# A change to a kernel

A Trainium2 kernel in Tile for eight cores. Each change is traced through the code before it is run; then its result is given, and at the end why.

## The inputs

From the reference program:

~~~python
D_MODEL = 1024
BATCH = 1
SEQ = 1024
DEPTH = 1
ATT_HEADS = 8
HEAD_DIM = 64
ATT_WIDTH = ATT_HEADS * HEAD_DIM
CONV_GROUPS = 8
CONV_WIDTH = D_MODEL - ATT_WIDTH
CONV_K = 3
IDX_HEADS = 8
IDX_DIM = 64
INDEX_TOPK_MAX = 256
Q_BLOCK = 128
ROPE_THETA = 10000.0
D_FF = -(-8 * D_MODEL // (3 * 256)) * 256
DEEPNORM_ALPHA = (2 * DEPTH) ** 0.25
DEEPNORM_BETA = (8 * DEPTH) ** -0.25
NORM_EPS = 1e-5
IN_SPLIT_SIZES = (ATT_WIDTH, ATT_WIDTH, ATT_WIDTH, IDX_HEADS * IDX_DIM, IDX_DIM, IDX_HEADS,
                  CONV_WIDTH, CONV_WIDTH, CONV_WIDTH)
IN_COLS = sum(IN_SPLIT_SIZES)
kernel_name = "hymba_conv_dsa_deepnorm_layer"
_drawn_inputs = setup_float32
def setup_float32(seed: int = 0) -> dict:
    key = jax.random.key(0)
    ks = jax.random.split(key, 12)
    f32 = jnp.float32
    x = jax.random.normal(ks[0], (BATCH, SEQ, D_MODEL), f32)
    w_in = jax.random.normal(ks[1], (DEPTH, D_MODEL, IN_COLS), f32) * D_MODEL ** -0.5
    conv_w = jax.random.normal(ks[2], (DEPTH, CONV_K, CONV_WIDTH), f32) * CONV_K ** -0.5
    mix_norm_g = 1.0 + 0.02 * jax.random.normal(ks[3], (DEPTH, D_MODEL), f32)
    w_out = jax.random.normal(ks[4], (DEPTH, D_MODEL, D_MODEL), f32) * (D_MODEL ** -0.5 * DEEPNORM_BETA)
    ln1_g = 1.0 + 0.02 * jax.random.normal(ks[5], (DEPTH, D_MODEL), f32)
    ln1_b = 0.02 * jax.random.normal(ks[6], (DEPTH, D_MODEL), f32)
    w_gate_up = jax.random.normal(ks[7], (DEPTH, D_MODEL, 2 * D_FF), f32) * D_MODEL ** -0.5
    w_down = jax.random.normal(ks[8], (DEPTH, D_FF, D_MODEL), f32) * (D_FF ** -0.5 * DEEPNORM_BETA)
    ln2_g = 1.0 + 0.02 * jax.random.normal(ks[9], (DEPTH, D_MODEL), f32)
    ln2_b = 0.02 * jax.random.normal(ks[10], (DEPTH, D_MODEL), f32)
    return {"x": x, "w_in": w_in, "conv_w": conv_w, "mix_norm_g": mix_norm_g, "w_out": w_out,
            "ln1_g": ln1_g, "ln1_b": ln1_b, "w_gate_up": w_gate_up, "w_down": w_down,
            "ln2_g": ln2_g, "ln2_b": ln2_b}
def setup_float32(seed=0):
    import zlib
    import numpy as np
    out = dict(_drawn_inputs(seed))
    spreads = {}
    factors = {}
    for name, (base, spread) in spreads.items():
        noise = np.random.default_rng([zlib.crc32(name.encode()), seed]).standard_normal(out[name].shape)
        drawn = base * np.exp(spread * noise) if base else spread * noise
        out[name] = __import__('jax').numpy.asarray(drawn.astype(out[name].dtype))
    for name, factor in factors.items():
        out[name] = (out[name] * factor).astype(out[name].dtype)
    return out
def setup_inputs():
    return {k: jnp.asarray(v).astype(jnp.bfloat16) for k, v in setup_float32(0).items()}
~~~

## The kernel

This version passes the check below. Lines that stand in the diff are not repeated here, as marked.

~~~python
# ... lines 1 to 4 stand in the diff
from concourse import dve_ops
F32 = mybir.dt.float32
BF = mybir.dt.bfloat16
F16 = mybir.dt.float16
ALU = mybir.AluOpType
ACTF = mybir.ActivationFunctionType
AX = mybir.AxisListType
P = 128
D = 1024
S = 1024
NC_ = 8
# ... lines 16 to 22 stand in the diff
    nc = tc.nc
    pid = nc.partition_id()
    groups = [list(range(8))]
# ... lines 26 to 42 stand in the diff
        wr = es.enter_context(tc.tile_pool(name="wr", bufs=1))
        wk = es.enter_context(tc.tile_pool(name="wk", bufs=2))
        KB = 1024
        R = [0, 24 * KB, 48 * KB, 72 * KB, 96 * KB, 120 * KB]
        def W(shape, dt, name, off):
            return wr.tile(shape, dt, name=name, offset=off)
        def G(tag, name, bufs=1):
            return wk.tile([P, 1024], F32, tag=tag, name=name, bufs=bufs)
        ps = es.enter_context(tc.tile_pool(name="ps", bufs=2, space=bass.MemoryType.PSUM))
        def T(shape, dt, name):
            return cpool.tile(shape, dt, name=name)
        def PB(dt=F32):
# ... lines 55 to 115 stand in the diff
            nc.vector.tensor_tensor(a[:], src, cb, op=ALU.mult)
            sl = sinb[:, 0:32].unsqueeze(1).to_broadcast([P, H, 32])
# ... lines 118 to 144 stand in the diff
        for j in range(4):
# ... lines 146 to 167 stand in the diff
        rope(qr[:], pq2[:, 0:512].rearrange("p (h d) -> p h d", h=8), 8)
        ptq = PT([P, 4, P], BF)
        for j in range(4):
# ... lines 171 to 181 stand in the diff
            for n in range(2):
                nc.tensor.matmul(pd[:, n * 512:(n + 1) * 512], lhsT=qiT[b0:b0 + 64, h // 2, :],
                                 rhs=kiA[b0:b0 + 64, 4 * n:4 * n + 4, :], start=True, stop=True)
            rl = wk.tile([P, S], F16, tag="b2", bufs=4, name="rl")
            if h % 2 == 0:
                nc.scalar.activation(rl[:], pd[:], ACTF.Relu, scale=1.0 / 64)
            else:
                nc.vector.tensor_scalar(rl[:], pd[:], 0.0, 1.0 / 64, op0=ALU.max, op1=ALU.mult)
            for n in range(2):
# ... lines 191 to 204 stand in the diff
            pc = PT([P, 512], F32)
            for (o, w0, c0, n) in ((0, 512, 0, 130), (130, 1024, 0, 130), (260, 0, 2, 128)):
# ... lines 207 to 339 stand in the diff
            for (o, w) in ((0, wgt[i]), (512, wut[i])):
                for k in range(8):
                    nc.tensor.matmul(pgu[:, o:o + cn], lhsT=x1T[:, k, :], rhs=w[:, k, :], start=(k == 0), stop=(k == 7))
            sg = wk.tile([P, 512], BF, tag="sg", name="sg")
            nc.scalar.activation(sg[:, 0:cn], pgu[:, 0:cn], ACTF.Silu)
            hh = wk.tile([P, 512], BF, tag="hh", name="hh")
            nc.vector.tensor_tensor(hh[:, 0:cn], sg[:, 0:cn], pgu[:, 512:512 + cn], op=ALU.mult)
            m = cn // P
            pth = PT([P, 4, P], BF)
# ... lines 349 to 366 stand in the diff
            cc.remote_dma_broadcast_einops(oA[:], o1[:], remote_sem=recv, repeat="R p f -> S p R f")
            cc.wait_inc(recv, 16, acquire=[oA[:]])
        for r in range(8):
            nc.sync.dma_start(out[0][r * P:(r + 1) * P, :], oA[:, r, :])
~~~

## The check

Each version is built for the chip and then run in the instruction-level simulator with its race detector on. The run must end, and the outputs must be finite and agree with the reference within bounds. A version can fail by a data race, a semaphore race, a deadlock, NaN or inf, wrong values, a read of memory that it has not written, or a refusal by the build. The simulator fills memory that was never written with NaN and refuses most reads of bytes that still belong to an earlier tile. Tile gives a tile its slot at its first write; tiles of one tag take their slots in the order in which the code first writes them, while other ready work may be reordered; a deadlock over slots is found when the kernel is built. The race detector takes semaphore waits and drains, with what follows from them, as order. Queue order serves between TensorE's matmuls and transposes, except in the row-tile case below; on another engine it does not order a compute instruction's write after an earlier compute instruction's read, whatever the distance. It also counts as data races, when nothing orders them, two engines on one PSUM bank and 32-partition quadrant, reads included; two matmuls from different row tiles of one tiling mode into one bank and quadrant; and two Pool instructions in which different Q7 cores both read or both write the same 16 partitions, the cores being counted from each operand's start partition. A wait on an engine's compute instruction covers its earlier compute instructions. Most reads of SBUF or PSUM bytes last written under another tensor's name are refused, padding included.

## Change 1, to the kernel above

~~~diff
--- before.py
+++ after.py
@@ -1,4 +1,5 @@
 import numpy as np
+from statistics import NormalDist
 import concourse.bass as bass
 from concourse import mybir
 from concourse.masks import make_identity
@@ -16,7 +17,9 @@
 DFF = 2816
 ALPHA = 2.0 ** 0.25
 EPS = 1e-5
+A2 = ALPHA * ALPHA
 BIG = -1.0e30
+TOPK = 256
 def input_shard_spec():
     return {}
 def kernel(tc, ins, outs):
@@ -26,17 +29,28 @@
     inv = 1.0 / (10000.0 ** (np.arange(0, 64, 2, dtype=np.float32) / 64.0))
     ang = np.arange(S, dtype=np.float32)[:, None] * inv[None, :].astype(np.float32)
     cos, sin = np.cos(ang), np.sin(ang)
-    tab_np = np.zeros((S, 130), np.float32)
+    TW = 136
+    tab_np = np.zeros((S, TW), np.float32)
     tab_np[:, 0:32] = cos
     tab_np[:, 32:64] = cos
     tab_np[:, 64:96] = -sin
     tab_np[:, 96:128] = sin
+    nkeys = np.arange(1, S + 1)
     tab_np[:, 128] = np.arange(S)
     tab_np[:, 129] = (np.arange(S) >= 128).astype(np.float32)
+    nd = NormalDist()
+    for i in range(256, S):
+        tab_np[i, 130] = 0.93 * nd.inv_cdf(1.0 - min(TOPK / (i + 1), 0.999))
+    spread = np.interp(nkeys, [256, 264, 270, 300, 330], [4.0, 2.0, 1.6, 1.0, 1.0])
+    tab_np[:, 131] = 0.22 * spread
+    tab_np[:, 132] = 0.07 * spread
+    tab_np[:, 133] = np.where(np.arange(S) < TOPK, -1.0e29, 3.0e38)
+    tab_np[:, 134] = np.minimum(TOPK, nkeys)
     tab_d = nc.inline_tensor(tab_np, name="ropetab")
     x = ins["x"]
     w_in, w_out, w_gu, w_dn = ins["w_in"], ins["w_out"], ins["w_gate_up"], ins["w_down"]
     out = outs[0]
+    SYNC = mybir.DependencyInfo(mybir.DependencyClass.Sync, mybir.DependencyReason.DATA)
     from contextlib import ExitStack
     with ExitStack() as es:
         cpool = es.enter_context(tc.tile_pool(name="c", bufs=1))
@@ -55,61 +69,58 @@
             return ps.tile([P, 1024], F32, tag="big", bufs=2, name="pbig")
         def PT(shape, dt):
             return ps.tile(shape, dt, tag="t", bufs=2, name="pt")
+        def ACC(name):
+            return ps.tile([P, 1024], F32, tag="acc", bufs=1, name=name)
         def B2(name):
             return wk.tile([P, 1024], BF, tag="b2", bufs=4, name=name)
-        tab = T([P, 130], F32, "tab")
-        nc.gpsimd.dma_start(tab[:], tab_d[bass.ds(pid * P, P), :])
-        x_sb = W([P, D], BF, "x_sb", R[2] + 16 * KB)
+        def tiny(name):
+            return wk.tile([P, 1], F32, tag="ty", bufs=8, name=name)
+        wv = w_in[0].rearrange("(t p) c -> p t c", p=P)
+        x_sb = W([P, D], BF, "x_sb", R[2] + 17 * KB)
         nc.sync.dma_start(x_sb[:], x[0][bass.ds(pid * P, P), :])
-        xh = W([2, D], BF, "xh", R[2] + 22 * KB)
-        nc.gpsimd.dma_start(xh[:], x[0][bass.ds((pid * P + 1022) % 1024, 2), :])
+        w_idx = W([P, 8, 584], BF, "w_idx", R[5])
+        nc.sync.dma_start(w_idx[:, 0:4, :], wv[:, 0:4, 1536:2120])
+        nc.sync.dma_start(w_idx[:, 4:8, :], wv[:, 4:8, 1536:2120])
+        tab = T([P, TW], F32, "tab")
+        nc.scalar.dma_start(tab[:], tab_d[bass.ds(pid * P, P), :])
+        xh = B2("xh")
+        nc.scalar.dma_start(xh[0:2, :], x[0][bass.ds((pid * P + 1022) % 1024, 2), :])
         sm = T([36, P], BF, "sm")
-        nc.gpsimd.dma_start(sm[0:8, :], ins["mix_norm_g"][0].rearrange("(t p) -> t p", p=P))
-        nc.gpsimd.dma_start(sm[8:16, :], ins["ln1_g"][0].rearrange("(t p) -> t p", p=P))
-        nc.gpsimd.dma_start(sm[16:24, :], ins["ln1_b"][0].rearrange("(t p) -> t p", p=P))
-        nc.gpsimd.dma_start(sm[24:36, :], ins["conv_w"][0].rearrange("k (t p) -> (k t) p", p=P))
-        def bcast(n):
-            t = B2(n)
-            nc.gpsimd.dma_start(t[:], ins[n][0].partition_broadcast(P))
-            return t
-        wv = w_in[0].rearrange("(t p) c -> p t c", p=P)
-        w_idx = W([P, 8, 584], BF, "w_idx", R[5])
+        nc.scalar.dma_start(sm[0:8, :], ins["mix_norm_g"][0].rearrange("(t p) -> t p", p=P))
+        nc.scalar.dma_start(sm[8:16, :], ins["ln1_g"][0].rearrange("(t p) -> t p", p=P))
+        nc.scalar.dma_start(sm[16:24, :], ins["ln1_b"][0].rearrange("(t p) -> t p", p=P))
+        nc.scalar.dma_start(sm[24:36, :], ins["conv_w"][0].rearrange("k (t p) -> (k t) p", p=P))
         w_k = W([P, 8, 512], BF, "w_k", R[3])
         w_v = W([P, 8, 512], BF, "w_v", R[3] + 8 * KB)
         w_q = W([P, 8, 512], BF, "w_q", R[3] + 16 * KB)
         w_cv = W([P, 8, 1536], BF, "w_cv", R[4])
-        nc.sync.dma_start(w_idx[:], wv[:, :, 1536:2120])
         nc.sync.dma_start(w_k[:], wv[:, :, 512:1024])
         nc.sync.dma_start(w_v[:], wv[:, :, 1024:1536])
-        nc.sync.dma_start(w_q[:], wv[:, :, 0:512])
-        nc.sync.dma_start(w_cv[:], wv[:, :, 2120:3656])
-        w_o = T([P, 8, D], BF, "w_o")
-        nc.sync.dma_start(w_o[:], w_out[0].rearrange("(t p) c -> p t c", p=P))
+        dma_q = nc.sync.dma_start(w_q[:], wv[:, :, 0:512])
         ident = T([P, P], BF, "ident")
         make_identity(nc, ident[:])
         ident16 = T([P, P], F16, "ident16")
         nc.vector.tensor_copy(ident16[:], ident[:])
+        ones = T([P, 1], BF, "ones")
+        nc.vector.memset(ones[:], 1.0)
+        mhalf = T([P, 1], F32, "mhalf")
+        nc.vector.memset(mhalf[:], -0.5)
+        phalf = T([P, 1], F32, "phalf")
+        nc.vector.memset(phalf[:], 0.5)
+        zeros = T([P, 260], BF, "zeros")
+        nc.gpsimd.memset(zeros[:], 0.0)
         xT = T([P, 8, 130], BF, "xT")
         pt = PT([P, 8, P], BF)
         for k in range(8):
             nc.tensor.transpose(pt[:, k, :], x_sb[:, k * P:(k + 1) * P], ident[:])
-        nc.vector.tensor_copy(xT[:, :, 2:130], pt[:])
-        pt = PT([P, 8, 2], BF)
-        for k in range(8):
-            nc.tensor.transpose(pt[:, k, :], xh[:, k * P:(k + 1) * P], ident[0:2, 0:2])
-        nc.vector.tensor_scalar(xT[:, :, 0:2], pt[:], tab[:, 129:130], None, op0=ALU.mult)
-        smT = T([P, 36], F32, "smT")
-        pt = PT([P, 36], BF)
-        nc.tensor.transpose(pt[:], sm[:], ident[0:36, 0:36])
-        nc.vector.tensor_copy(smT[:], pt[:])
-        g_mix, l1g, l1b = smT[:, 0:8], smT[:, 8:16], smT[:, 16:24]
+        nc.vector.tensor_copy(xT[:, 0:4, 2:130], pt[:, 0:4, :])
+        nc.scalar.copy(xT[:, 4:8, 2:130], pt[:, 4:8, :])
         def proj(dst, w, n):
             for k in range(8):
                 nc.tensor.matmul(dst, lhsT=xT[:, k, 2:130], rhs=w[:, k, :] if n is None else w[:, k, n[0]:n[1]],
                                  start=(k == 0), stop=(k == 7))
         cosb, sinb = tab[:, 0:64], tab[:, 64:128]
-        def rope(dst, src, H, eng=None):
-            e = eng or nc.vector
+        def rope(dst, src, H):
             a = wk.tile([P, H, 64], F32, tag="rt" if H == 8 else "rs", bufs=2, name="ra")
             b = wk.tile([P, H, 64], F32, tag="rt" if H == 8 else "rs", bufs=2, name="rb")
             cb = cosb.unsqueeze(1).to_broadcast([P, H, 64])
@@ -118,27 +129,31 @@
             sh = sinb[:, 32:64].unsqueeze(1).to_broadcast([P, H, 32])
             nc.vector.tensor_tensor(b[:, :, 0:32], src[:, :, 32:64], sl, op=ALU.mult)
             nc.vector.tensor_tensor(b[:, :, 32:64], src[:, :, 0:32], sh, op=ALU.mult)
-            nc.gpsimd.tensor_tensor(dst, a[:], b[:], op=ALU.add)
+            if H == 1:
+                nc.vector.tensor_tensor(dst, a[:], b[:], op=ALU.add)
+            else:
+                nc.gpsimd.tensor_tensor(dst, a[:], b[:], op=ALU.add)
         pq = PB()
+        proj(pq[:, 512:584], w_idx, (512, 584))
         proj(pq[:, 0:512], w_idx, (0, 512))
-        proj(pq[:, 512:584], w_idx, (512, 584))
         kid = T([P, 2, 64], F16, "kid")
         rope(kid[:, 0:1, :], pq[:, 512:576].rearrange("p (h d) -> p h d", h=1), 1)
-        nc.gpsimd.tensor_copy(kid[:, 1, :], kid[:, 0, :])
+        nc.vector.tensor_copy(kid[:, 1, :], kid[:, 0, :])
         ptk = PT([P, P], F16)
         nc.tensor.transpose(ptk[:], kid[:].rearrange("p h d -> p (h d)"), ident16[:])
         kiT = T([P, P], F16, "kiT")
-        nc.vector.tensor_copy(kiT[:], ptk[:])
+        ki_ev = nc.vector.tensor_copy(kiT[:], ptk[:])
         kiA = W([P, 8, P], F16, "kiA", R[5] + 9 * KB + 512)
         with tc.collective(replica_groups=groups, shared_outs=[kiA[:]], sems=1) as cc:
             (recv,) = cc.sems
             cc.remote_dma_broadcast_einops(kiA[:], kiT[:], remote_sem=recv, repeat="R p f -> S p R f")
             cc.wait_inc(recv, 16, acquire=[kiA[:]])
+        tc.add_manual_dep(dma_q.ins, ki_ev.ins.name, SYNC)
         qi = wk.tile([P, 8, 64], F16, tag="kq", bufs=2, name="qi")
         rope(qi[:], pq[:, 0:512].rearrange("p (h d) -> p h d", h=8), 8)
         wi = T([P, 8], F32, "wi")
         nc.vector.tensor_copy(wi[:], pq[:, 576:584])
-        diag = W([P, 8, P], F16, "diag", R[2] + 20 * KB)
+        diag = W([P, 8, P], F16, "diag", R[2] + 21 * KB + 512)
         for h in range(8):
             nc.gpsimd.tensor_scalar(diag[:, h, :], ident16[:], wi[:, h:h + 1], None, op0=ALU.mult)
         ptq = PT([P, 4, P], F16)
@@ -146,22 +161,67 @@
             nc.tensor.transpose(ptq[:, j, :], qi[:, 2 * j:2 * j + 2, :].rearrange("p h d -> p (h d)"), ident16[:])
         qiT = T([P, 4, P], F16, "qiT")
         nc.vector.tensor_copy(qiT[:], ptq[:])
+        VW = 520
+        KW = 512 + VW
         pkv = PB()
         proj(pkv[:, 0:512], w_k, None)
         proj(pkv[:, 512:1024], w_v, None)
-        kv = W([P, 1024], BF, "kv", R[2] + 18 * KB)
-        nc.scalar.copy(kv[:, 512:1024], pkv[:, 512:1024])
+        kv = W([P, KW], BF, "kv", R[2] + 19 * KB)
+        kvv = kv[:, 512:KW].rearrange("p (h d) -> p h d", h=8)
+        nc.gpsimd.memset(kvv[:, :, 64:65], 1.0)
+        nc.scalar.copy(kvv[:, :, 0:64], pkv[:, 512:1024].rearrange("p (h d) -> p h d", h=8))
         kr = wk.tile([P, 8, 64], BF, tag="kq", bufs=2, name="kr")
         rope(kr[:], pkv[:, 0:512].rearrange("p (h d) -> p h d", h=8), 8)
         ptq = PT([P, 4, P], BF)
         for j in range(4):
             nc.tensor.transpose(ptq[:, j, :], kr[:, 2 * j:2 * j + 2, :].rearrange("p h d -> p (h d)"), ident[:])
-        nc.scalar.copy(kv[:, 0:512], ptq[:].rearrange("p a b -> p (a b)"))
-        kvA = W([P, 8, 1024], BF, "kvA", R[2])
+        kv_ev = nc.scalar.copy(kv[:, 0:512], ptq[:].rearrange("p a b -> p (a b)"))
+        kvA = W([P, 8, KW], BF, "kvA", R[2])
         with tc.collective(replica_groups=groups, shared_outs=[kvA[:]], sems=1) as cc:
             (recv,) = cc.sems
             cc.remote_dma_broadcast_einops(kvA[:], kv[:], remote_sem=recv, repeat="R p f -> S p R f")
             cc.wait_inc(recv, 16, acquire=[kvA[:]])
+        dma_cv = nc.sync.dma_start(w_cv[:], wv[:, :, 2120:3656])
+        tc.add_manual_dep(dma_cv.ins, kv_ev.ins.name, SYNC)
+        w_o = T([P, 8, D], BF, "w_o")
+        nc.sync.dma_start(w_o[:], w_out[0].rearrange("(t p) c -> p t c", p=P))
+        g2 = T([P, D], BF, "g2")
+        b2 = T([P, D], BF, "b2_")
+        nc.sync.dma_start(g2[:], ins["ln2_g"][0].partition_broadcast(P))
+        nc.sync.dma_start(b2[:], ins["ln2_b"][0].partition_broadcast(P))
+        wg = w_gu[0].rearrange("(t p) c -> p t c", p=P)
+        wd = w_dn[0].rearrange("(t p) c -> p t c", p=P)
+        chunks = [(0, 512, R[0]), (512, 512, R[1]), (1024, 512, R[4]), (1536, 256, R[5]), (1792, 512, R[3]), (2304, 512, R[2])]
+        wgt, wut, wdt = [], [], []
+        def load_chunk(i):
+            c0, cn, off = chunks[i]
+            b = cn * 16
+            g_ = W([P, 8, cn], BF, f"wg{i}", off)
+            u_ = W([P, 8, cn], BF, f"wu{i}", off + b)
+            d_ = W([P, cn // P, D], BF, f"wd{i}", off + 2 * b)
+            nc.sync.dma_start(g_[:], wg[:, :, c0:c0 + cn])
+            nc.sync.dma_start(u_[:], wg[:, :, DFF + c0:DFF + c0 + cn])
+            nc.sync.dma_start(d_[:], wd[:, c0 // P:(c0 + cn) // P, :])
+            wgt.append(g_); wut.append(u_); wdt.append(d_)
+        load_chunk(0)
+        load_chunk(1)
+        pt = PT([P, 8, 2], BF)
+        for k in range(8):
+            nc.tensor.transpose(pt[:, k, :], xh[0:2, k * P:(k + 1) * P], ident[0:2, 0:2])
+        nc.vector.tensor_scalar(xT[:, :, 0:2], pt[:], tab[:, 129:130], None, op0=ALU.mult)
+        smT = T([P, 36], F32, "smT")
+        pt = PT([P, 36], BF)
+        nc.tensor.transpose(pt[:], sm[:], ident[0:36, 0:36])
+        nc.vector.tensor_copy(smT[:], pt[:])
+        g_mix, l1g, l1b = smT[:, 0:8], smT[:, 8:16], smT[:, 16:24]
+        iot = G("lm", "iot", 2)
+        nc.gpsimd.iota(iot[:], pattern=[[1, S]], base=0, channel_multiplier=0, allow_small_or_imprecise_dtypes=True)
+        caus = G("lm", "caus", 2)
+        nc.gpsimd.tensor_scalar(caus[:], iot[:], tab[:, 128:129], BIG, op0=ALU.is_gt, op1=ALU.mult)
+        iot41 = T([P, 41], F32, "iot41")
+        nc.gpsimd.tensor_copy(iot41[:], iot[:, 0:41])
+        nc.gpsimd.tensor_scalar(iot[:], iot[:], -1.0e-30, None, op0=ALU.mult)
+        nc.gpsimd.tensor_tensor(caus[:], caus[:], iot[:], op=ALU.add)
         pq2 = PB()
         proj(pq2[:, 0:512], w_q, None)
         qr = wk.tile([P, 8, 64], BF, tag="kq", bufs=2, name="qr")
@@ -171,11 +231,7 @@
             nc.tensor.transpose(ptq[:, j, :], qr[:, 2 * j:2 * j + 2, :].rearrange("p h d -> p (h d)"), ident[:])
         qT = T([P, 4, P], BF, "qT")
         nc.scalar.copy(qT[:], ptq[:])
-        iot = G("lm", "iot", 2)
-        nc.gpsimd.iota(iot[:], pattern=[[1, S]], base=0, channel_multiplier=0, allow_small_or_imprecise_dtypes=True)
-        caus = wk.tile([P, S], BF, tag="cs", bufs=1, name="caus")
-        nc.gpsimd.tensor_scalar(caus[:], iot[:], tab[:, 128:129], BIG, op0=ALU.is_gt, op1=ALU.mult)
-        sc = ps.tile([P, 1024], F32, tag="acc", bufs=1, name="sc")
+        sc = ACC("sc")
         for h in range(8):
             b0 = 64 * (h % 2)
             pd = PB()
@@ -191,14 +247,74 @@
                 nc.tensor.matmul(sc[:, n * 512:(n + 1) * 512], lhsT=diag[:, h, :], rhs=rl[:, n * 512:(n + 1) * 512],
                                  start=(h == 0), stop=(h == 7))
         s = G("s", "s")
+        bst = T([P, 2, 6], F32, "bst")
+        bmv = T([P, 2], F32, "bmv")
+        for n in range(2):
+            nc.vector.bn_stats(bst[:, n, :], sc[:, n * 512:(n + 1) * 512])
+        nc.vector.bn_aggr(bmv[:], bst[:].rearrange("p a b -> p (a b)"))
+        sd = T([P, 1], F32, "sd")
+        nc.gpsimd.tensor_tensor(sd[:], bmv[:, 1:2], phalf[:], op=ALU.pow)
         nc.vector.tensor_tensor(s[:], sc[:], caus[:], op=ALU.add)
-        m8 = T([P, 8], F32, "m8")
-        for r in range(32):
-            nc.vector.max(m8[:], s[:])
-            nc.vector.match_replace(s[:], m8[:], s[:], -3.0e38)
-        mb = wk.tile([P, S], BF, tag="mb", bufs=1, name="mb")
-        nc.vector.tensor_scalar(mb[:], s[:], -2.0e38, BIG, op0=ALU.is_gt, op1=ALU.mult)
-        nc.vector.tensor_tensor(mb[:], mb[:], caus[:], op=ALU.add)
+        thr = tiny("thr")
+        nc.vector.scalar_tensor_tensor(thr[:], sd[:], tab[:, 130:131], bmv[:, 0:1], op0=ALU.mult, op1=ALU.add)
+        AIM = 240.0
+        for it in range(2):
+            dd = tiny("dd")
+            nc.vector.tensor_tensor(dd[:], sd[:], tab[:, 131 + it:132 + it], op=ALU.mult)
+            nhi = tiny("nhi")
+            nc.vector.scalar_tensor_tensor(nhi[:], thr[:], -1.0, dd[:], op0=ALU.mult, op1=ALU.subtract)
+            sg = tiny("sg")
+            jk = B2("jk")
+            nc.scalar.activation(jk[:], s[:], ACTF.Sign, bias=nhi[:], accum_out=sg[:])
+            tlo = tiny("tlo")
+            nc.vector.tensor_tensor(tlo[:], thr[:], dd[:], op=ALU.subtract)
+            ca = tiny("ca")
+            jk2 = B2("jk2")
+            nc.vector.tensor_scalar(jk2[:], s[:], tlo[:], -509.5, op0=ALU.is_ge, op1=ALU.add, accum_out=ca[:])
+            dif = tiny("dif")
+            nc.vector.scalar_tensor_tensor(dif[:], sg[:], -0.5, ca[:], op0=ALU.mult, op1=ALU.add)
+            num = tiny("num")
+            nc.vector.scalar_tensor_tensor(num[:], sg[:], 0.5, ca[:], op0=ALU.mult, op1=ALU.add)
+            nc.vector.reciprocal(dif[:], dif[:])
+            nc.vector.scalar_tensor_tensor(num[:], num[:], 1021.5 - 2 * AIM, dif[:], op0=ALU.add, op1=ALU.mult)
+            nc.vector.tensor_scalar(num[:], num[:], 1.5, -1.5, op0=ALU.min, op1=ALU.max)
+            t2 = tiny("thr2")
+            nc.vector.scalar_tensor_tensor(t2[:], num[:], dd[:], thr[:], op0=ALU.mult, op1=ALU.add)
+            thr = t2
+        vals = T([P, 41], F32, "vals")
+        nc.gpsimd.tensor_copy(vals[:, 0:1], thr[:])
+        cnt = tiny("cnt")
+        mge = B2("mge")
+        nc.vector.tensor_scalar(mge[:], s[:], thr[:], -256.0, op0=ALU.is_ge, op1=ALU.add, accum_out=cnt[:])
+        cand = G("lm", "cand", 2)
+        nc.vector.scalar_tensor_tensor(cand[:], mge[:], -2.0 ** 101, s[:], op0=ALU.mult, op1=ALU.add)
+        need = tiny("need")
+        nc.vector.tensor_scalar(need[:], cnt[:], -1.0, None, op0=ALU.mult)
+        red = T([P, 16, 8], F32, "red")
+        cg = cand[:].rearrange("p (a b) -> p b a", b=16)
+        for g in range(16):
+            nc.vector.max(red[:, g, :], cg[:, g, :])
+        red2 = red[:].rearrange("p a b -> p (a b)")
+        for r in range(5):
+            m8 = vals[:, 1 + 8 * r:9 + 8 * r]
+            nc.vector.max(m8, red2)
+            if r < 4:
+                nc.vector.match_replace(red2, m8, red2, -3.0e38)
+        v = tiny("v")
+        jk3 = T([P, 41], F32, "jk3")
+        nc.vector.scalar_tensor_tensor(jk3[:], iot41[:], need[:], vals[:], op0=ALU.is_equal, op1=ALU.mult, accum_out=v[:])
+        nc.vector.tensor_tensor(v[:], v[:], tab[:, 133:134], op=ALU.min)
+        m01 = wk.tile([P, S], BF, tag="mb", bufs=1, name="m01")
+        nsel = T([P, 1], F32, "nsel")
+        nc.vector.tensor_scalar(m01[:], s[:], v[:], 0.0, op0=ALU.is_ge, op1=ALU.add, accum_out=nsel[:])
+        pT = W([P, 8, 8, P], BF, "pT", R[3])
+        for r in range(8):
+            pl = PB()
+            for h in range(8):
+                b0 = 64 * (h % 2)
+                nc.tensor.matmul(pl[:, h * P:(h + 1) * P], lhsT=kvA[b0:b0 + 64, r, (h // 2) * P:(h // 2 + 1) * P],
+                                 rhs=qT[b0:b0 + 64, h // 2, :], start=True, stop=True)
+            nc.scalar.activation(pT[:, r, :, :].rearrange("p h q -> p (h q)"), pl[:], ACTF.Exp, scale=0.125)
         cT = T([P, 4, P], BF, "cT")
         sqc = T([P, 4, P], BF, "sqc")
         for t in range(4):
@@ -207,133 +323,173 @@
                 for k in range(8):
                     nc.tensor.matmul(pc[:, o:o + n], lhsT=w_cv[:, k, w0 + t * P:w0 + (t + 1) * P],
                                      rhs=xT[:, k, c0:130], start=(k == 0), stop=(k == 7))
+            pcs = wk.tile([P, 388], F32, tag="pcs", bufs=1, name="pcs")
+            nc.scalar.copy(pcs[:], pc[:, 0:388])
             u = wk.tile([P, 130], F32, tag="u", name="u")
-            gc = wk.tile([P, 130], F32, tag="gc", name="gc")
-            nc.scalar.copy(gc[:], pc[:, 0:130])
-            nc.vector.tensor_tensor(u[:], gc[:], pc[:, 130:260], op=ALU.mult)
+            nc.gpsimd.tensor_tensor(u[:], pcs[:, 0:130], pcs[:, 130:260], op=ALU.mult)
             y = wk.tile([P, P], F32, tag="cy", name="cy")
-            nc.vector.tensor_scalar(y[:], u[:, 0:128], smT[:, 24 + t:25 + t], None, op0=ALU.mult)
-            nc.vector.scalar_tensor_tensor(y[:], u[:, 1:129], smT[:, 28 + t:29 + t], y[:], op0=ALU.mult, op1=ALU.add)
-            nc.vector.scalar_tensor_tensor(y[:], u[:, 2:130], smT[:, 32 + t:33 + t], y[:], op0=ALU.mult, op1=ALU.add)
-            nc.vector.tensor_tensor(y[:], y[:], pc[:, 260:388], op=ALU.mult)
+            y2 = wk.tile([P, P], F32, tag="cy2", bufs=1, name="cy2")
+            nc.gpsimd.tensor_scalar(y[:], u[:, 0:128], smT[:, 24 + t:25 + t], None, op0=ALU.mult)
+            nc.gpsimd.tensor_scalar(y2[:], u[:, 1:129], smT[:, 28 + t:29 + t], None, op0=ALU.mult)
+            nc.gpsimd.tensor_tensor(y[:], y[:], y2[:], op=ALU.add)
+            nc.gpsimd.tensor_scalar(y2[:], u[:, 2:130], smT[:, 32 + t:33 + t], None, op0=ALU.mult)
+            nc.gpsimd.tensor_tensor(y[:], y[:], y2[:], op=ALU.add)
+            nc.gpsimd.tensor_tensor(y[:], y[:], pcs[:, 260:388], op=ALU.mult)
             nc.gpsimd.tensor_tensor(sqc[:, t, :], y[:], y[:], op=ALU.mult)
             nc.gpsimd.tensor_scalar(cT[:, t, :], y[:], g_mix[:, 4 + t:5 + t], None, op0=ALU.mult)
-        ones = T([P, 1], BF, "ones")
-        nc.vector.memset(ones[:], 1.0)
-        mhalf = T([P, 1], F32, "mhalf")
-        nc.vector.memset(mhalf[:], -0.5)
         def rpow(dst, src, scale, eps):
-            tmp = wk.tile([P, 1], F32, tag="rp", name="rp")
+            tmp = tiny("rp")
             nc.vector.tensor_scalar(tmp[:], src, scale, eps, op0=ALU.mult, op1=ALU.add)
             nc.gpsimd.tensor_tensor(dst, tmp[:], mhalf[:], op=ALU.pow)
         pss = PT([P, 1], F32)
         for t in range(4):
             nc.tensor.matmul(pss[:], lhsT=sqc[:, t, :], rhs=ones[:], start=(t == 0), stop=(t == 3))
         rc = T([P, 1], F32, "rc")
-        rpow(rc[:], pss[:], 1.0 / 512, EPS)
+        rpow(rc[:], pss[:], A2 / 512, A2 * EPS)
         pc2 = PB()
         for n in range(2):
             for t in range(4):
                 nc.tensor.matmul(pc2[:, n * 512:(n + 1) * 512], lhsT=cT[:, t, :], rhs=w_o[:, 4 + t, n * 512:(n + 1) * 512],
                                  start=(t == 0), stop=(t == 3))
-        z = G("z", "z")
-        xa = G("lm", "xa", 2)
-        nc.scalar.mul(xa[:], x_sb[:], ALPHA)
-        nc.vector.scalar_tensor_tensor(z[:], pc2[:], rc[:], xa[:], op0=ALU.mult, op1=ALU.add)
-        pa = ps.tile([P, 1024], F32, tag="acc", bufs=1, name="pa")
-        mx = T([P, 8], F32, "mx")
-        nb = T([P, 8], F32, "nb")
-        sums = T([P, 8], F32, "sums")
-        for h in range(8):
-            b0 = 64 * (h % 2)
-            j = h // 2
-            pl = PB()
+        zc = T([P, D], BF, "zc")
+        nc.scalar.activation(zc[:], pc2[:], ACTF.Copy, scale=rc[:])
+        load_chunk(2)
+        load_chunk(3)
+        an = T([P, 8, 64], F32, "an")
+        an2 = an[:].rearrange("p h d -> p (h d)")
+        x1T = T([P, 8, P], BF, "x1T")
+        def pw_start():
+            pw = PB()
             for n in range(2):
-                nc.tensor.matmul(pl[:, n * 512:(n + 1) * 512], lhsT=qT[b0:b0 + 64, j, :],
-                                 rhs=kvA[b0:b0 + 64, 4 * n:4 * n + 4, j * P:(j + 1) * P], start=True, stop=True)
-            lm = G("lm", "lm", 2)
-            nc.vector.custom_op(dve_ops.TENSOR_TENSOR_REDUCE_ADD_MAX, out=lm[:], in0=pl[:], in1=mb[:], s0=-3.0e38, s1=1.0,
-                                accum_out=mx[:, h:h + 1])
-            nc.vector.tensor_scalar(nb[:, h:h + 1], mx[:, h:h + 1], -0.125, None, op0=ALU.mult)
-            pr = wk.tile([P, S], BF, tag="b2", bufs=4, name="pr")
-            nc.scalar.activation(pr[:], lm[:], ACTF.Exp, bias=nb[:, h:h + 1], scale=0.125, accum_out=sums[:, h:h + 1])
-            ptp = PT([P, 8, P], BF)
+                nc.tensor.matmul(pw[:, n * 512:(n + 1) * 512], lhsT=ident[:], rhs=x_sb[:, n * 512:(n + 1) * 512], start=True, stop=False)
+                nc.tensor.matmul(pw[:, n * 512:(n + 1) * 512], lhsT=ident[:], rhs=zc[:, n * 512:(n + 1) * 512], start=False, stop=False)
+            return pw
+        def mixer_tail(pw):
+            sqa = wk.tile([P, 512], F32, tag="rt", bufs=2, name="sqa")
+            ssa = tiny("ssa")
+            nc.vector.scalar_tensor_tensor(sqa[:], an2, 1.0, an2, op0=ALU.mult, op1=ALU.mult, accum_out=ssa[:])
+            ra = tiny("ra_")
+            rpow(ra[:], ssa[:], A2 / 512, A2 * EPS)
+            ab = B2("ab")
+            nc.vector.tensor_scalar(ab[:, 0:512], an2, ra[:], None, op0=ALU.mult)
+            pta = PT([P, 4, P], BF)
+            for j in range(4):
+                nc.tensor.transpose(pta[:, j, :], ab[:, j * P:(j + 1) * P], ident[:])
+            aT = wk.tile([P, 4, P], BF, tag="kq", bufs=2, name="aT")
+            for j in range(4):
+                if j % 2 == 0:
+                    nc.vector.tensor_scalar(aT[:, j, :], pta[:, j, :], g_mix[:, j:j + 1], None, op0=ALU.mult)
+                else:
+                    nc.scalar.activation(aT[:, j, :], pta[:, j, :], ACTF.Copy, scale=g_mix[:, j:j + 1])
+            for n in range(2):
+                for t in range(4):
+                    nc.tensor.matmul(pw[:, n * 512:(n + 1) * 512], lhsT=aT[:, t, :], rhs=w_o[:, t, n * 512:(n + 1) * 512],
+                                     start=False, stop=(t == 3))
+            mv, rstd = ln_stats(pw, EPS / A2)
+            xn = B2("xn")
+            nc.vector.tensor_scalar(xn[:], pw[:], mv[:, 0:1], rstd[:], op0=ALU.subtract, op1=ALU.mult)
+            ptx = PT([P, 8, P], BF)
             for k in range(8):
-                nc.tensor.transpose(ptp[:, k, :], pr[:, k * P:(k + 1) * P], ident[:])
-            pT = wk.tile([P, 8, P], BF, tag="b2", bufs=4, name="pT")
-            if h % 2 == 0:
-                nc.scalar.copy(pT[:], ptp[:])
-            else:
-                nc.vector.tensor_copy(pT[:], ptp[:])
+                nc.tensor.transpose(ptx[:, k, :], xn[:, k * P:(k + 1) * P], ident[:])
             for k in range(8):
-                nc.tensor.matmul(pa[:, h * 64:(h + 1) * 64], lhsT=pT[:, k, :], rhs=kvA[:, k, 512 + h * 64:512 + (h + 1) * 64],
-                                 start=(k == 0), stop=(k == 7))
+                if k % 2 == 0:
+                    nc.vector.tensor_scalar(x1T[:, k, :], ptx[:, k, :], l1g[:, k:k + 1], l1b[:, k:k + 1], op0=ALU.mult, op1=ALU.add)
+                else:
+                    nc.scalar.activation(x1T[:, k, :], ptx[:, k, :], ACTF.Identity, bias=l1b[:, k:k + 1], scale=l1g[:, k:k + 1])
+        def ln_stats(src, eps):
+            st = wk.tile([P, 2, 6], F32, tag="lst", bufs=2, name="st")
+            mv = wk.tile([P, 2], F32, tag="lmv", bufs=2, name="mv")
+            for n in range(2):
+                nc.vector.bn_stats(st[:, n, :], src[:, n * 512:(n + 1) * 512])
+            nc.vector.bn_aggr(mv[:], st[:].rearrange("p a b -> p (a b)"))
+            rstd = tiny("rstd")
+            rpow(rstd[:], mv[:, 1:2], 1.0, eps)
+            return mv, rstd
+        pv = ACC("pv")
+        for b in range(2):
+            nc.tensor.matmul(pv[:, b * 512:b * 512 + 260], lhsT=zeros[:, 0:P], rhs=zeros[:, 0:260], start=True, stop=False)
+        pm = PT([P, 8, P], BF)
+        for r in range(8):
+            nc.tensor.transpose(pm[:, r, :], m01[:, r * P:(r + 1) * P], ident[:])
+        mT = B2("mT")
+        nc.vector.tensor_copy(mT[:, 0:512], pm[:, 0:4, :].rearrange("p a b -> p (a b)"))
+        nc.scalar.copy(mT[:, 512:1024], pm[:, 4:8, :].rearrange("p a b -> p (a b)"))
+        pw = pw_start()
+        for r in range(8):
+            e = nc.gpsimd if r in (3, 7) else nc.vector
+            e.tensor_tensor(pT[:, r, :, :], pT[:, r, :, :], mT[:, r * P:(r + 1) * P].unsqueeze(1).to_broadcast([P, 8, P]), op=ALU.mult)
+        for r in (0, 1, 2, 4, 5, 3, 6, 7):
+            for h in range(8):
+                o = (h // 4) * 512 + (h % 4) * 65
+                nc.tensor.matmul(pv[:, o:o + 65], lhsT=pT[:, r, h, :], rhs=kvA[:, r, 512 + h * 65:512 + (h + 1) * 65],
+                                 start=False, stop=(r == 7))
+        pvv = [pv[:, b * 512:b * 512 + 260].rearrange("p (h d) -> p h d", h=4) for b in range(2)]
+        den = T([P, 8], F32, "den")
+        for b in range(2):
+            nc.vector.tensor_copy(den[:, 4 * b:4 * b + 4], pvv[b][:, :, 64])
         rs = T([P, 8], F32, "rs")
-        nc.vector.reciprocal(rs[:], sums[:])
-        an = wk.tile([P, 8, 64], F32, tag="rt", bufs=2, name="an")
-        nc.vector.tensor_tensor(an[:], pa[:, 0:512].rearrange("p (h d) -> p h d", h=8),
-                                rs[:].unsqueeze(2).to_broadcast([P, 8, 64]), op=ALU.mult)
-        an2 = an[:].rearrange("p h d -> p (h d)")
-        sqa = wk.tile([P, 512], F32, tag="rt", bufs=2, name="sqa")
-        ssa = T([P, 1], F32, "ssa")
-        nc.scalar.activation(sqa[:], an2, ACTF.Square, accum_out=ssa[:])
-        ra = T([P, 1], F32, "ra_")
-        rpow(ra[:], ssa[:], 1.0 / 512, EPS)
-        ab = B2("ab")
-        nc.vector.tensor_scalar(ab[:, 0:512], an2, ra[:], None, op0=ALU.mult)
-        pta = PT([P, 4, P], BF)
-        for j in range(4):
-            nc.tensor.transpose(pta[:, j, :], ab[:, j * P:(j + 1) * P], ident[:])
-        aT = T([P, 4, P], BF, "aT")
-        for j in range(4):
-            nc.vector.tensor_scalar(aT[:, j, :], pta[:, j, :], g_mix[:, j:j + 1], None, op0=ALU.mult)
-        pw = PB()
-        for n in range(2):
-            for t in range(4):
-                nc.tensor.matmul(pw[:, n * 512:(n + 1) * 512], lhsT=aT[:, t, :], rhs=w_o[:, t, n * 512:(n + 1) * 512],
-                                 start=(t == 0), stop=(t == 3))
-        y1 = G("s", "y1")
-        def layer_norm_stats(src_psum, res, dst, tag):
-            st = T([P, 2, 6], F32, "st" + tag)
-            mv = T([P, 2], F32, "mv" + tag)
-            for n in range(2):
-                sl = slice(n * 512, (n + 1) * 512)
-                nc.vector.tensor_tensor(dst[:, sl], src_psum[:, sl], res[:, sl], op=ALU.add)
-                nc.vector.bn_stats(st[:, n, :], dst[:, sl])
-            nc.vector.bn_aggr(mv[:], st[:].rearrange("p a b -> p (a b)"))
-            rstd = T([P, 1], F32, "rstd" + tag)
-            rpow(rstd[:], mv[:, 1:2], 1.0, EPS)
-            return mv, rstd
-        mv1, rstd1 = layer_norm_stats(pw, z, y1, "1")
-        xn = B2("xn")
-        nc.vector.tensor_scalar(xn[:], y1[:], mv1[:, 0:1], rstd1[:], op0=ALU.subtract, op1=ALU.mult)
-        x1T = T([P, 8, P], BF, "x1T")
-        ptx = PT([P, 8, P], BF)
+        nc.vector.reciprocal(rs[:], den[:])
+        for b in range(2):
+            nc.vector.tensor_tensor(an[:, 4 * b:4 * b + 4, :], pvv[b][:, :, 0:64],
+                                    rs[:, 4 * b:4 * b + 4].unsqueeze(2).to_broadcast([P, 4, 64]), op=ALU.mult)
+        mixer_tail(pw)
+        ok8 = T([P, 8], F32, "ok8")
+        ok = tiny("ok")
+        nc.vector.tensor_scalar(ok8[:], den[:], 1.0e-25, None, op0=ALU.is_ge)
+        ok9 = T([P, 8], F32, "ok9")
+        nc.vector.scalar_tensor_tensor(ok9[:], den[:], 1.0e30, ok8[:], op0=ALU.is_le, op1=ALU.mult, accum_out=ok[:])
+        okb = T([P, 1], BF, "okb")
+        nc.vector.scalar_tensor_tensor(okb[:], nsel[:], tab[:, 134:135], ok[:], op0=ALU.is_equal, op1=ALU.mult)
+        pok = PT([1, 1], F32)
+        nc.tensor.matmul(pok[:], lhsT=okb[:], rhs=ones[:], start=True, stop=True)
+        oki = T([1, 1], mybir.dt.int32, "oki")
+        nc.vector.tensor_copy(oki[:], pok[:])
+        load_chunk(4)
+        bad = nc.values_load(oki[0:1, 0:1], engines=(mybir.EngineType.PE, mybir.EngineType.DVE, mybir.EngineType.Activation, mybir.EngineType.Pool), min_val=0, max_val=1024)
+        with tc.If(bad < 1024):
+            m8 = wk.tile([P, 8], F32, tag="m8", bufs=1, name="m8")
+            for r in range(32):
+                nc.vector.max(m8[:], s[:])
+                nc.vector.match_replace(s[:], m8[:], s[:], -3.0e38)
+            mb = wk.tile([P, S], BF, tag="mb", bufs=1, name="mb")
+            cz = wk.tile([P, S], BF, tag="b2", bufs=4, name="cz")
+            io = G("lm", "io", 2)
+            nc.gpsimd.iota(io[:], pattern=[[1, S]], base=0, channel_multiplier=0, allow_small_or_imprecise_dtypes=True)
+            nc.vector.tensor_scalar(cz[:], io[:], tab[:, 128:129], BIG, op0=ALU.is_gt, op1=ALU.mult)
+            nc.vector.tensor_scalar(mb[:], s[:], -2.0e38, BIG, op0=ALU.is_gt, op1=ALU.mult)
+            nc.vector.tensor_tensor(mb[:], mb[:], cz[:], op=ALU.add)
+            mx = wk.tile([P, 8], F32, tag="mx", bufs=1, name="mx")
+            nb = wk.tile([P, 8], F32, tag="nb", bufs=1, name="nb")
+            sums = wk.tile([P, 8], F32, tag="sums", bufs=1, name="sums")
+            for h in range(8):
+                b0 = 64 * (h % 2)
+                j = h // 2
+                pl = PB()
+                for n in range(2):
+                    nc.tensor.matmul(pl[:, n * 512:(n + 1) * 512], lhsT=qT[b0:b0 + 64, j, :],
+                                     rhs=kvA[b0:b0 + 64, 4 * n:4 * n + 4, j * P:(j + 1) * P], start=True, stop=True)
+                lm = G("lm", "lm", 2)
+                nc.vector.custom_op(dve_ops.TENSOR_TENSOR_REDUCE_ADD_MAX, out=lm[:], in0=pl[:], in1=mb[:], s0=-3.0e38, s1=1.0,
+                                    accum_out=mx[:, h:h + 1])
+                nc.vector.tensor_scalar(nb[:, h:h + 1], mx[:, h:h + 1], -0.125, None, op0=ALU.mult)
+                pr = B2("pr")
+                nc.scalar.activation(pr[:], lm[:], ACTF.Exp, bias=nb[:, h:h + 1], scale=0.125, accum_out=sums[:, h:h + 1])
+                ptp = PT([P, 8, P], BF)
+                for k in range(8):
+                    nc.tensor.transpose(ptp[:, k, :], pr[:, k * P:(k + 1) * P], ident[:])
+                pTs = B2("pTs")
+                nc.vector.tensor_copy(pTs[:], ptp[:].rearrange("p a b -> p (a b)"))
+                pa = PT([P, 64], F32)
+                for k in range(8):
+                    nc.tensor.matmul(pa[:], lhsT=pTs[:, k * P:(k + 1) * P], rhs=kvA[:, k, 512 + h * 65:512 + h * 65 + 64],
+                                     start=(k == 0), stop=(k == 7))
+                nc.vector.reciprocal(mx[:, h:h + 1], sums[:, h:h + 1])
+                nc.vector.tensor_scalar(an[:, h, :], pa[:], mx[:, h:h + 1], None, op0=ALU.mult)
+            mixer_tail(pw_start())
+        load_chunk(5)
+        pd2 = ACC("pdn")
         for k in range(8):
-            nc.tensor.transpose(ptx[:, k, :], xn[:, k * P:(k + 1) * P], ident[:])
-        for k in range(8):
-            if k % 2 == 0:
-                nc.vector.tensor_scalar(x1T[:, k, :], ptx[:, k, :], l1g[:, k:k + 1], l1b[:, k:k + 1], op0=ALU.mult, op1=ALU.add)
-            else:
-                nc.scalar.activation(x1T[:, k, :], ptx[:, k, :], ACTF.Identity, bias=l1b[:, k:k + 1], scale=l1g[:, k:k + 1])
-        r1 = G("lm", "r1", 2)
-        nc.gpsimd.tensor_tensor(r1[:], xn[:], bcast("ln1_g")[:], op=ALU.mult)
-        nc.gpsimd.tensor_tensor(r1[:], r1[:], bcast("ln1_b")[:], op=ALU.add)
-        nc.gpsimd.tensor_scalar(r1[:], r1[:], ALPHA, None, op0=ALU.mult)
-        wg = w_gu[0].rearrange("(t p) c -> p t c", p=P)
-        wd = w_dn[0].rearrange("(t p) c -> p t c", p=P)
-        pd2 = ps.tile([P, 1024], F32, tag="acc", bufs=1, name="pdn")
-        chunks = [(0, 512, R[0]), (512, 512, R[1]), (1024, 512, R[3]), (1536, 512, R[4]), (2048, 256, R[5]), (2304, 512, R[2])]
-        wgt, wut, wdt = [], [], []
-        for i, (c0, cn, off) in enumerate(chunks):
-            b = cn * 16
-            g_ = W([P, 8, cn], BF, f"wg{i}", off)
-            u_ = W([P, 8, cn], BF, f"wu{i}", off + b)
-            d_ = W([P, cn // P, D], BF, f"wd{i}", off + 2 * b)
-            nc.sync.dma_start(g_[:], wg[:, :, c0:c0 + cn])
-            nc.sync.dma_start(u_[:], wg[:, :, DFF + c0:DFF + c0 + cn])
-            nc.sync.dma_start(d_[:], wd[:, c0 // P:(c0 + cn) // P, :])
-            wgt.append(g_); wut.append(u_); wdt.append(d_)
+            nc.tensor.matmul(pd2[:, k * P:(k + 1) * P], lhsT=x1T[:, k, :], rhs=ident[:], start=(k % 4 == 0), stop=False)
         kk = 0
         for i, (c0, cn, _) in enumerate(chunks):
             pgu = PB()
@@ -349,18 +505,18 @@
             for q_ in range(m):
                 nc.tensor.transpose(pth[:, q_, :], hh[:, q_ * P:(q_ + 1) * P], ident[:])
             hT = wk.tile([P, 4, P], BF, tag="hT", name="hT")
-            nc.vector.tensor_copy(hT[:, 0:m, :], pth[:, 0:m, :])
+            nc.vector.tensor_scalar(hT[:, 0:m, :], pth[:, 0:m, :], 1.0 / ALPHA, None, op0=ALU.mult)
             for q_ in range(m):
                 for n in range(2):
                     nc.tensor.matmul(pd2[:, n * 512:(n + 1) * 512], lhsT=hT[:, q_, :], rhs=wdt[i][:, q_, n * 512:(n + 1) * 512],
-                                     start=(kk == 0), stop=(kk == 21))
+                                     start=False, stop=(kk == 21))
                 kk += 1
-        y2 = G("z", "y2")
-        mv2, rstd2 = layer_norm_stats(pd2, r1, y2, "2")
+        mv2, rstd2 = ln_stats(pd2, EPS / A2)
+        o0 = B2("o0")
         o1 = B2("o1")
-        nc.vector.tensor_scalar(y2[:], y2[:], mv2[:, 0:1], rstd2[:], op0=ALU.subtract, op1=ALU.mult)
-        nc.vector.tensor_tensor(y2[:], y2[:], bcast("ln2_g")[:], op=ALU.mult)
-        nc.vector.tensor_tensor(o1[:], y2[:], bcast("ln2_b")[:], op=ALU.add)
+        nc.vector.tensor_scalar(o0[:], pd2[:], mv2[:, 0:1], rstd2[:], op0=ALU.subtract, op1=ALU.mult)
+        nc.vector.tensor_tensor(o0[:], o0[:], g2[:], op=ALU.mult)
+        nc.vector.tensor_tensor(o1[:], o0[:], b2[:], op=ALU.add)
         oA = W([P, 8, D], BF, "oA", R[0])
         with tc.collective(replica_groups=groups, shared_outs=[oA[:]], sems=1) as cc:
             (recv,) = cc.sems
~~~

### Trace

1. Hunks in order.
- Constants: `TW = 136`, table columns 130 to 134, `A2`, `SYNC`.
- Loads: they move to the scalar and sync queues; `w_idx` comes in halves; `dma_q` and `dma_cv` get manual dependencies; `xh` takes tag "b2".
- Setup: `ones`, `phalf`, `zeros`; `pt` is evacuated by two engines.
- KV: row width 1032 with a ones column; `x_sb`, `kv` and `diag` move inside R[2].
- Chunks: `load_chunk` is spread out, with a new order over R.
- Top-k: statistical threshold, tag "ty" with bufs=8, `cand`, `vals`, `m01`.
- Logits: `pT` at R[3]; all eight heads write one `pl`.
- Conv: moves to Pool through `pcs`.
- Mixer: `pw_start`, `mixer_tail`, `pv` on tag "acc", and a fallback under `tc.If`.
- FFN: residual through the identity into `pd2`; `hT` scaled by 1/ALPHA.

2. R[2] layout. `kvA` is 8 x 1032 x 2 = 16,512 bytes, below `x_sb` at 17 KB = 17,408. `x_sb` ends at 19 KB. `kv` is 2,064 bytes from 19 KB, so it ends 16 bytes past 21 KB; `diag` starts at 21 KB + 512 and ends at 23.5 KB. No overlap. `kiA` ends at R[5] + 11.5 KB, and chunk 3 takes 12 KB there.

3. Is the whole of `kv` written before the broadcast? `kvv[:, :, 64:65]` gets 1.0, `kvv[:, :, 0:64]` the values, and `kv[:, 0:512]` the keys. 512 + 8 x 65 = 1032, so every column is covered under its own name.

4. SBUF in bytes, each tile rounded to 32.
- wr ends at 120 KB + 12 KB = 135,168.
- Pool c: `w_o` 16,384; `g2`, `b2` 4,096; `xT` 2,080; `zc`, `an`, `x1T` 6,144; `cT`, `sqc`, `qiT`, `qT` 4,096; the rest about 4,128; in all 36,928.
- Pool wk: s 4,096; lm 8,192; b2 8,192; rt 4,096; rs 512; kq 2,048; mb 2,048; pcs 1,568; u 1,088; cy and cy2 1,536; sg, hh, hT 6,144; small ones 576; in all 40,096.
- The sum is 212,192, against about 212,800 (about 208 KiB). It fits by about 600 bytes.

5. Can the manual dependencies form a cycle? `dma_q` is tied to `ki_ev`, which needs `w_idx`, `tab` and `x_sb` but not `w_q`. `dma_cv` is tied to `kv_ev`, which needs `w_k` but not `w_cv`. Neither direction of the edge closes a loop in the printed lines.

6. Tag "ty", first trip: thr, dd, nhi, sg, tlo, ca, dif, num fill eight slots. `t2` is the ninth while thr, dd and num are live. nhi, sg, tlo, ca and dif have had their last readers before the write of `t2`, and slots come from a free pool. Second trip: thr is the old `t2`, and the same count holds. Afterwards `thr`, `cnt`, `need`, `v` are few. No cycle over slots.

7. PSUM space: big 2 x 2 banks, t 2 x 1, acc 1 x 2, eight in all. `pw` holds one big slot until `mixer_tail` ends, and nothing in between asks for two others at once. `sc`, `pv` and `pdn` follow each other on "acc", each after the last reader of the former.

8. `nc.vector.tensor_copy(xT[:, 0:4, 2:130], pt[:, 0:4, :])` and `nc.scalar.copy(xT[:, 4:8, 2:130], pt[:, 4:8, :])` read one 2 KiB bank from two engines. Could they collide? Within one tensor Tile serialises a same-bank pair of different engines. `pm`, `pta` and `ptx` are covered by the same ordering.

9. Logits. The lines are `pl = PB()`, then for each h `b0 = 64 * (h % 2)` and `nc.tensor.matmul(pl[:, h * P:(h + 1) * P], lhsT=kvA[b0:b0 + 64, r, ...], rhs=qT[b0:b0 + 64, h // 2, :], ...)`. Run r = 0:
- h = 0: partitions 0 to 63, row tile 0, columns 0 to 127, bytes 0 to 511 of the first bank.
- h = 1: partitions 64 to 127, row tile 64, columns 128 to 255, the same bank.
- h = 2: row tile 0 again; h = 3: row tile 64, columns 384 to 511, same bank.
- h = 4 to 7: the same alternation in the second bank.
M is 128, so all four quadrants are written each time. K is 64 and M is 128 in every one, so the tiling mode is the same.

10. Does anything order h = 0 before h = 1? Both are TensorE writes to disjoint columns of one tile, with no wait or other engine between. Tile gives two TensorE instructions queue order only, which is not enough across row tiles of one tiling mode in one bank and quadrant. The Trainium skill's PSUM page states that different row tiles cannot access one bank at the same time, that software must synchronise them, and that two such writes into one bank and quadrant raise a collision. The check counts exactly this pair as a data race.

11. Did the old code have the pair? Its `pl` was taken inside the head loop, with two matmuls of one `b0` into separate banks, so a bank held one row tile per tile life; reuse came only after other engines had read it. The score loop with `pd = PB()` inside `for h` still has that form. The new `pl` is taken once per r, outside the head loop. For r = 3 and r = 7 nothing differs: the pairs recur on each trip, 8 times over.

12. Remaining places. `pv`: the zero matmul with start=True sets the bits on 260 columns of each bank, the 65-wide blocks reach 4 x 65 = 260, and each has K = 128, so no row tiles. `pd2`: start at k = 0 and k = 4, one per bank; k = 1 to 3 find clear bits and overwrite; `kk` runs 4+4+4+2+4+4 = 22, so the last is 21. Scaling by 1/ALPHA with `EPS / A2` leaves the layer norm unchanged. Pool operands (`pcs`, `bmv`, `pT`, `mT`) are all in SBUF. `load_chunk(4)` rewrites R[3] after the readers of `pT`, and `load_chunk(5)` follows the fallback that reads `kvA`.

13. Weighing. The race in step 9 is on the main path, outside the `tc.If`, and does not depend on data or schedule: h = 0 and h = 1 have nothing between them. No build refusal or slot cycle was found ahead of it, and the values look sound. The forecast is a data race between the row tiles of the logits matmuls in one bank of `pl`.

Verdict before the run: it fails with a data race (chance of passing: 6 in 100).

### Result

The version failed with a data race.

~~~text
concourse.bass_interp.WorkerRaceCondition: Worker process crashed during simulation: 3 (exit code 1), 7 (exit code 1)
Worker 3 raised bass_rust.PsumBankConflict: PSUM bank conflict (core 2): PE WRITE(pbig_476) and the earlier PE WRITE(pbig_476) both use PSUM bank 4, partitions 0-31, and nothing orders them: the earlier instruction is PE instruction #410 and engine PE is only synchronized with PE instructions through #396. PSUM collision: two Tensor Engine matmuls from different row tiles (stationary operands at SBUF partitions 0 and 64, tiling mode 64x128) write the same PSUM bank quadrant (partitions 0-127 and 0-127) without ordering. The PE array runs different row tiles of one tiling mode concurrently; on  [cut]
Prior Instruction I-477 :  PE Matmult out=[dt.float32@pbig_476_set:[[1024, 128], [1, 128]]] in=[dt.bfloat16@qT_321_set:[[512, 64], [1, 128]], dt.bfloat16@kvA_254_set:[[8256, 64], [1, 128]]] start_tensor_calc=True stop_tensor_calc=True tile_size=(64, 128) tile_position=(0, 0) ldweights=False  layer=timed_kernel
Current Instruction I-478 :  PE Matmult out=[dt.float32@pbig_476_set+128:[[1024, 128], [1, 128]]] in=[dt.bfloat16@qT_321_set+32768:[[512, 64], [1, 128]], dt.bfloat16@kvA_254_set+528384:[[8256, 64], [1, 128]]] start_tensor_calc=True stop_tensor_calc=True tile_size=(64, 128) tile_position=(64, 0) ldweights=False  layer=timed_kernel
Prior Instruction Traceback:
File "kernel.py", line 315, in kernel
nc.tensor.matmul(pl[:, h * P:(h + 1) * P], lhsT=kvA[b0:b0 + 64, r, (h // 2) * P:(h // 2 + 1) * P],
Current Instruction Traceback:
File "kernel.py", line 315, in kernel
nc.tensor.matmul(pl[:,
~~~

## Trying a fix

Steps 9 and 10 found this fault. I-477 and I-478 are the h = 0 and h = 1 logits matmuls: row tiles 0 and 64, `pbig_476` columns 0 and 128, both PSUM bank 4. Each row tile needs its own bank of `pl`, with `pT` read in matching order.

~~~diff
--- before.py
+++ after.py
@@ -313,5 +313,6 @@
             for h in range(8):
                 b0 = 64 * (h % 2)
-                nc.tensor.matmul(pl[:, h * P:(h + 1) * P], lhsT=kvA[b0:b0 + 64, r, (h // 2) * P:(h // 2 + 1) * P],
+                c = (4 * (h % 2) + h // 2) * P
+                nc.tensor.matmul(pl[:, c:c + P], lhsT=kvA[b0:b0 + 64, r, (h // 2) * P:(h // 2 + 1) * P],
                                  rhs=qT[b0:b0 + 64, h // 2, :], start=True, stop=True)
             nc.scalar.activation(pT[:, r, :, :].rearrange("p h q -> p (h q)"), pl[:], ACTF.Exp, scale=0.125)
@@ -422,5 +423,5 @@
             for h in range(8):
                 o = (h // 4) * 512 + (h % 4) * 65
-                nc.tensor.matmul(pv[:, o:o + 65], lhsT=pT[:, r, h, :], rhs=kvA[:, r, 512 + h * 65:512 + (h + 1) * 65],
+                nc.tensor.matmul(pv[:, o:o + 65], lhsT=pT[:, r, 4 * (h % 2) + h // 2, :], rhs=kvA[:, r, 512 + h * 65:512 + (h + 1) * 65],
                                  start=False, stop=(r == 7))
         pvv = [pv[:, b * 512:b * 512 + 260].rearrange("p (h d) -> p h d", h=4) for b in range(2)]
~~~

Even heads now fill bank 0 of `pl` and odd heads bank 1, so no bank sees two row tiles before `Exp` reads it. The mask is the same for all heads, and the `pv` matmul picks the permuted block, so the values stay. Sizes and slots do not change. The risk is a fault that the early stop hid: the Pool convolution, the threshold count or the `tc.If` fallback. That risk is moderate. Chance of passing: 80 in 100.

The patched version stopped with an error in the simulator.

~~~text
concourse.bass_interp.WorkerFailure: Worker process crashed during simulation: 1 (exit code 1), 2 (exit code 1), 3 (exit code 1), 4 (exit code 1), 5 (exit code 1), 6 (exit code 1), 7 (exit code 1), 8 (exit code 1)
Worker 1 raised RuntimeError: I-833: start=False matmul into pv_748 outside an open accumulation group in that PSUM bank (none started, already stopped, or the data belongs to another group): missing start=True?
(The other workers' errors are in this exception's `raised`, and on stderr.)
~~~

### A second try, on top of the first

The bank conflict is gone, so the first cause held; a fault that it hid now shows. I-833 is a `start=False` matmul into `pv_748` with no open group in its bank. The two `zeros` matmuls open one group per bank, shared by four heads. The line `start=False, stop=(r == 7))` closes it at h = 0, and h = 1, 2, 3 of r = 7 follow into the same bank; h = 4 does the same to 5, 6, 7. Counting numbers from `pv_748`, tiles included, puts I-833 at r = 7, h = 1. Change 1 brought in this line, and step 12 looked only at the group's start. The stop has to come with each bank's last matmul, h = 3 and h = 7. `pw` and `pd2` each stop once per bank, on their last matmul, and need no edit.

~~~diff
--- before.py
+++ after.py
@@ -424,5 +424,5 @@
                 o = (h // 4) * 512 + (h % 4) * 65
                 nc.tensor.matmul(pv[:, o:o + 65], lhsT=pT[:, r, 4 * (h % 2) + h // 2, :], rhs=kvA[:, r, 512 + h * 65:512 + (h + 1) * 65],
-                                 start=False, stop=(r == 7))
+                                 start=False, stop=(r == 7 and h % 4 == 3))
         pvv = [pv[:, b * 512:b * 512 + 260].rearrange("p (h d) -> p h d", h=4) for b in range(2)]
         den = T([P, 8], F32, "den")
~~~

The order of r ends with 7, so h = 3 and h = 7 of that trip are the last matmuls of their banks, and the group of each bank stays open for all the others. The sums do not change. No tile or byte count moves. What remains unproved is the code behind this stop: `pd2` adds into columns that its start did not cover, though in an open group, and the `tc.If` path and the output values are untested. Chance of passing: 82 in 100.

The patched version passed the check.

The pass confirms both mends together: one row tile per bank of `pl`, and one stop per bank of `pv`. It also shows that the opening matmuls of `pd2` hold as written; no run tested the stop alone. Those matmuls do not add into uncovered columns, as the second try puts it: each start clears the bits of its whole bank, so k = 1 to 3 and k = 5 to 7 overwrite. It does not show that the `tc.If` arm was taken, and the patched version was not run on a chip. The patch cures the race by placement, with no added wait, and gives up no part of the change. No other printed place needs mending.

## Why change 1 failed

Queue order alone does not serve between matmuls of different row tiles of one tiling mode in one bank and quadrant. The message says so, and so does the Trainium skill's PSUM page. The old `pl` and the score loop were safe because each head had its own tile.

The second rule is about groups. Here, where each matmul into `pv` writes all four quadrants, a bank's group stays open until a matmul with `stop=True`, and the check refuses a `start=False` matmul after that with no open group in its bank. The stop closes the bank's group, not the columns of one head, so heads that share one group need one stop, on the last matmul of the group. The kernel before the change opened and closed one group per head in `pa`.

The race is real on a chip too: that page measured error 1004 from 4 fp32 columns per matmul up, and here there are 128. The early stop differs: the page measured no observable effect of the last-matmul flag on hardware, so that fault is one of the check's group rule, and the second try's edit by itself only quiets the check. Not run on a chip.

The trace in hindsight. The forecast of the result was right. Steps 9, 10 and 11 decided it and hold: the alternation of `b0` inside one bank of `pl`, the order that is missing across row tiles, and the reason why the earlier form was safe. Recounted, step 4 gives 135,168 + 36,928 + 40,096 = 212,192 bytes, about 600 below about 212,800, and step 12 gives 22 values of `kk`. The result settles the build doubts of steps 4 to 7: the program was built.

Step 12 fell short on `pv`. It checked the opening matmul, the 260 columns and the row tiles, but not where `stop=(r == 7)` falls among the four heads of a bank. The first run ended too early to show this; the first try's run did. Its reading of `pd2`, with starts at k = 0 and k = 4 only, agrees with the pass of the patched version, which leaves those lines as they were. Nothing rested on left-out lines.

To carry over. When a loop over heads is changed to share one PSUM tile, list for each matmul the stationary operand's start partition, the bank it writes and its start and stop flags. With K = 64 slices at 0 and 64, give each row tile its own bank or tile and change the later reads to the same order, or order the two row tiles by a wait. Where heads share a bank's accumulation group, stop it only at the bank's last matmul.
